# A change to a kernel

A Trainium2 kernel in raw Bass. Each change is traced through the code before it is run; then its result is given, and at the end why.

## The inputs

From the reference program:

~~~python
D_MODEL = 1024
BATCH = 1
SEQ = 512
DEPTH = 2
HEAD_DIM = 64
MLA_HEADS = 8
MLA_NOPE = 64
MLA_ROPE = 32
MLA_V = 64
MLA_Q_LORA = 384
MLA_KV_LORA = 256
ROPE_THETA = 10000.0
SWA_HEADS = 8
SWA_KV_HEADS = 2
SWA_WINDOW = 128
REL_BUCKETS = 32
REL_MAX_DIST = 128
FOX_HEADS = 16
D_FF = 4 * D_MODEL
D_PLE = 256
BLOCK_Q = 128
DN_ALPHA = (2 * DEPTH) ** 0.25
DN_BETA = (8 * DEPTH) ** -0.25
NORM_EPS = 1e-5
NEG_INF = -1e30
N_EVEN = (DEPTH + 1) // 2
N_ODD = DEPTH // 2
EVEN_SPLIT = (MLA_Q_LORA, MLA_KV_LORA, MLA_ROPE, SWA_HEADS * HEAD_DIM,
              SWA_KV_HEADS * HEAD_DIM, SWA_KV_HEADS * HEAD_DIM)
EVEN_IN = MLA_Q_LORA + MLA_KV_LORA + MLA_ROPE + (SWA_HEADS + 2 * SWA_KV_HEADS) * HEAD_DIM
EVEN_MIX = MLA_HEADS * MLA_V + SWA_HEADS * HEAD_DIM
ODD_SPLIT = (FOX_HEADS * HEAD_DIM, FOX_HEADS * HEAD_DIM, FOX_HEADS * HEAD_DIM, FOX_HEADS)
ODD_IN = 3 * FOX_HEADS * HEAD_DIM + FOX_HEADS
ODD_MIX = FOX_HEADS * HEAD_DIM
DEPTH_2 = 1
GLA_HEADS = 4
GLA_DK = 64
def setup_inputs(seed=0):
    out = dict(first_inputs(seed))
    for name, value in second_inputs(seed + 1).items():
        if name != "x":
            out[name + "_2"] = value
    return out
def setup_inputs(seed=0):
    import zlib
    import numpy as np
    out = dict(_drawn_inputs(seed))
    spreads = {}
    factors = {'ev_q_norm': 8.0,
     'ev_kv_norm': 8.0,
     'ev_sinks': 32.602,
     'ple_b_gate': 7.487,
     'b_gate_2': 8.0,
     'gla_norm_g_2': 7.882,
     'norm2_g_2': 4.797,
     'norm_f_g_2': 22.575,
     'rel_bias': 3.003}
    for name, (base, spread) in spreads.items():
        noise = np.random.default_rng([zlib.crc32(name.encode()), seed]).standard_normal(out[name].shape)
        drawn = base * np.exp(spread * noise) if base else spread * noise
        out[name] = __import__('jax').numpy.asarray(drawn.astype(out[name].dtype))
    for name, factor in factors.items():
        out[name] = (out[name] * factor).astype(out[name].dtype)
    return out
~~~

## The kernel

This version passes the check below. Parts that the changes do not touch are left out, as marked.

~~~python
from contextlib import ExitStack
import numpy as np
import concourse.bass as bass
from concourse import mybir
F32 = mybir.dt.float32
F32R = mybir.dt.float32r
ALU = mybir.AluOpType
ACT = mybir.ActivationFunctionType
P = 128
S = 512
T = S // P
D = 1024
# ... lines 13 to 16 left out
WS = 2
DEPTH = 2
ALPHA = (2 * DEPTH) ** 0.25
LN_EPS, RMS_EPS = 1e-5, 1e-6
BIG = 1e30
HD = 64
MLA_H, SWA_H, FOX_H = 8, 8, 16
ROPE = 32
MLA_SCALE = (HD + ROPE) ** -0.5
Q_LORA, KV_LORA = 384, 256
BUCKETS, MAX_DIST, WINDOW = 32, 128, 128
D_FF, D_FF2 = 4096, 2816
HT_TILES = D_FF // P
PLE_K = 2
GLA_H, DK, DV, GCH = 4, 64, 128, 64
NCH = S // GCH
RANK = 16
GATE_NORM = 16.0
STAGES = [("cq", 4), ("ckv", 4), ("qs", 4), ("kn", 1), ("uq", 3), ("vm", 1), ("out0", 8),
          ("up0", 32), ("down0", 32), ("ple0", 10),
          ("fox", 24), ("out1", 8), ("up1", 32), ("down1", 32), ("ple1", 10),
          ("gla", 24), ("out2", 8), ("ffn", 44), ("down2", 22)]
FIRST, CHUNKS = {}, 0
for _name, _n in STAGES:
    FIRST[_name] = CHUNKS
    CHUNKS += _n
CAUSAL_AT = [0, 128, 384, 768]
WINDOW_AT = [0, 128, 384, 640]
CAUSAL_S = [(0, 0), (2, 0), (0, 128), (1, 0)]
WINDOW_S = [(0, 0), (0, 128), (1, 0), (1, 256)]
CAUSAL_ORDER = [(3, 1), (0, 3), (2, 3), (1, 4)]
WINDOW_ORDER = [(0, 2), (1, 2), (2, 4), (3, 4)]
CAUSAL_T = [0, 512, 1024, 896]
WINDOW_T = [0, 256, 512, 768]
LATENTS = (3, 4, 0, 1, 2)
CONST_ALL = 16 * 10
E_FIRST = 6
E_FOX = 12
FOX0 = 16
SPLIT_K = 3
HALVES = (slice(0, S // 2), slice(S // 2, S))
def ready_parts(b, k, half):
    base = KD + (KD + SPLIT_K) * b
    return base + (half * SPLIT_K + k + 1 if k < SPLIT_K else SPLIT_K + k + 1)
def kind_of(h):
    return "mla" if h < MLA_H else "swa" if h < FOX0 else "fox"
def block_order(kind):
    return WINDOW_ORDER if kind == "swa" else CAUSAL_ORDER
def item_slot(h):
    return h % 2 if h < MLA_H else h // 2 % 2
def prob_slots(h):
    return 3 if h < FOX0 else 4
def staged_count(h):
    if h < MLA_H:
        return h
    pair = (h - MLA_H) // 2
    if h < FOX0:
        return MLA_H + 1 + (0, 2, 3, 4)[pair]
    return MLA_H + 5 + 2 * ((h - FOX0) // 2 + 1)
# ... lines 76 to 81 stand in the diff
    j = (h - MLA_H) // 2
    return j + 4 * (h % 2)
def out_tile(h):
    return h // 2 if h < FOX0 else (h - FOX0) // 2
class Order:
    def __init__(self, engine, sem):
        self.engine, self.sem, self.n, self.extra = engine, sem, 0, 0
    def __call__(self, instruction):
        self.n += 1
        instruction.then_inc(self.sem, 1)
        self.engine.wait_ge(self.sem, self.n + self.extra)
    def mark(self, instruction):
        self.n += 1
        instruction.then_inc(self.sem, 1)
    def settled(self):
        self.engine.wait_ge(self.sem, self.n + self.extra)
    def stand(self):
        self.n += 1
        self.engine.sem_inc(self.sem, 1)
def over_chunks(engine, a, b, body):
    n = (b - a) // RAW
    if n > 1:
        with engine.Fori(0, n) as i:
            for j in range(a, a + RAW):
                body(i, j)
    elif n:
        for j in range(a, a + RAW):
            body(0, j)
    for j in range(a + n * RAW, b):
        body(0, j)
def program(nc, d, out):
    ctx = ExitStack()
    with ctx:
        def sb(name, shape, dt=F32, at=ctx):
            return at.enter_context(nc.sbuf_tensor(name, shape, dt))
        def sem(name):
            return ctx.enter_context(nc.semaphore(name))
        X = sb("X", [P, T, D])
        XTH = sb("XTH", [P, KD, S], F32R)
        XTL = sb("XTL", [P, KD, S], F32R)
        RW = sb("RW", [P, RAW, CHUNK])
        WH = sb("WH", [P, WS, CHUNK], F32R)
        WL = sb("WL", [P, WS, CHUNK], F32R)
        IDENT = sb("IDENT", [P, P])
        MASKROW = sb("MASKROW", [P, S])
        CHUNKTRI = sb("CHUNKTRI", [P, P])
        IDENT_R = sb("IDENT_R", [P, P], F32R)
        TRI_R = sb("TRI_R", [P, P], F32R)
        CHUNKTRI_R = sb("CHUNKTRI_R", [P, P], F32R)
        IDLE = sb("IDLE", [P, P], F32R)
        ZERO = sb("ZERO", [P, P], F32R)
        SPARE = sb("SPARE", [P, 64])
        EPS = sb("EPS", [P, 2])
        GAINS = sb("GAINS", [P, 7, KD])
        BIASES = sb("BIASES", [P, 4, KD])
        ONE = sb("ONE", [P, 1])
        MV = sb("MV", [P, T, 2])
        STD = sb("STD", [P, T])
        RSTD = sb("RSTD", [P, T])
# ... lines 141 to 144 left out
        PS = ctx.enter_context(nc.psum_tensor("PS", [P, 8, S], F32))
        PSF = PS[:, :, :].rearrange("p b n -> p (b n)")
# ... lines 147 to 179 left out
        PTH = sb("PTH", [P, 2, 1280], F32R, at=attend)
        PTL = sb("PTL", [P, 2, 1280], F32R, at=attend)
# ... lines 182 to 335 left out
        normed = sem("normalised")
        last_normed = sem("last_normalised")
        turned = sem("probs_turned")
        pt_hi = sem("probs_hi")
        pt_lo = sem("probs_lo")
# ... lines 341 to 404 left out
        def _(sp):
            def load(i, j):
                if j >= RAW:
                    sp.wait_ge(lo_split, j - RAW + 1 + RAW * i)
                sp.dma_start(RW[:, j % RAW, :], d["stream"][RAW * i + j]).then_inc(landed[j % RAW], 16)
            sp.dma_start(RW[:, 0, 0:UNIT], d["stream"][0][:, 0:UNIT]).then_inc(half_landed, 16)
            sp.dma_start(RW[:, 0, UNIT:], d["stream"][0][:, UNIT:]).then_inc(landed[0], 16)
            for j in range(1, RAW):
                if j >= 2:
                    sp.wait_ge(xs_landed[j - 2], 16)
                load(0, j)
            def load_row(h):
                if h == FOX0:
                    sp.wait_ge(rows_stored, 16)
                if h >= FOX0 + 2:
                    sp.wait_ge(masked, 4 * (h - 1))
                src = d["gate_rows"][h - FOX0:h - FOX0 + 1, :].to_broadcast([P, S])
                sp.dma_start(BC[:, h % 2, :], src).then_inc(bc_landed[h % 2], 16)
            over_chunks(sp, RAW, FIRST["fox"] + 19, load)
            load_row(FOX0)
            load_row(FOX0 + 1)
            over_chunks(sp, FIRST["fox"] + 19, FIRST["out1"] + RAW, load)
            for h in range(FOX0 + 2, FOX0 + FOX_H):
                load_row(h)
            over_chunks(sp, FIRST["out1"] + RAW, CHUNKS, load)
            ends = [(t, slice(0, D)) for t in range(T - 1)] + [(T - 1, half) for half in OUT_HALVES]
            for j, (t, w) in enumerate(ends):
                sp.wait_ge(y_ready, Y_BASE[7] + j + 1)
                sp.dma_start(out[:, t, w], X[:, t, w]).then_inc(out_stored, 16)
            sp.wait_ge(out_stored, 16 * len(ends))
        @block.gpsimd
        def _(pool):
            own = Order(pool, pool_own)
            def cut(i, j, b=None):
                pool.wait_ge(landed[j % RAW], 16 * (j // RAW + 1) + 16 * i)
                if j >= WS:
                    pool.wait_ge(chunk_used, j - WS + 1 + RAW * i)
                pool.sem_inc(hi_split, 1)
                pool.tensor_scalar(WH[:, j % WS, :], RW[:, j % RAW, :], 1.0, 1.0,
                                   ALU.mult, ALU.mult).then_inc(hi_split, 1)
                pool.wait_ge(hi_split, 2 * (j + 1) + 2 * RAW * i)
                if b is not None:
                    pool.wait_ge(xt_ready, ready_parts(b, SPLIT_K - 1, 0))
                pool.tensor_tensor(WL[:, j % WS, :], RW[:, j % RAW, :], WH[:, j % WS, :].bitcast(F32),
                                   ALU.subtract).then_inc(lo_split, 1)
            def stage(hi, lo, src, done):
                own(pool.tensor_scalar(hi, src, 1.0, 1.0, ALU.mult, ALU.mult))
                pool.tensor_tensor(lo, src, hi.bitcast(F32), ALU.subtract).then_inc(done, 1)
            def stage_mla(h):
                s = h % 2
                stage(AQH[0:96, s, :], AQL[0:96, s, :], QM[0:96, h, :], staged)
            def stage_pair(s, q, k):
                stage(AQH[:, s, :], AQL[:, s, :], q, staged)
                stage(AKH[:, s, :], AKL[:, s, :], k, staged)
            def stage_queries(s, q):
                stage(AQH[:, s, :], AQL[:, s, :], q, staged)
            def stage_values(s, v):
                stage(AVH[:, s, :, :], AVL[:, s, :, :], v, vstaged)
            def normalise(h):
                kind, s = kind_of(h), h % prob_slots(h)
                pool.wait_ge(summed, h + 1)
                at = (WINDOW_AT + [896]) if kind == "swa" else (CAUSAL_AT + [1280])
# ... lines 467 to 472 stand in the diff
                w = slice(UNIT * half, UNIT * (half + 1))
                pool.wait_ge(here, 16)
                pool.tensor_scalar(WH[:, 0, w], RW[:, 0, w], 1.0, 1.0, ALU.mult, ALU.mult).then_inc(hi_split, 1)
                pool.wait_ge(hi_split, half + 1)
                pool.tensor_tensor(WL[:, 0, w], RW[:, 0, w], WH[:, 0, w].bitcast(F32),
                                   ALU.subtract).then_inc(done, 1)
            cut(0, 1)
            pool.wait_ge(hi_split, 6)
            pool.tensor_tensor(WL[:, 0, :], RW[:, 2, :], WH[:, 0, :].bitcast(F32),
                               ALU.subtract).then_inc(lo_split, 1)
            cut(0, 3)
            over_chunks(pool, RAW, FIRST["out0"], cut)
            pool.wait_ge(plain_out, 4)
            pool.wait_ge(first_staged, 1)
            stage_mla(1)
            pool.wait_ge(plain_out, 5)
            stage_values(0, VM[:, :, 0:P])
            normalise(0)
            pool.wait_ge(scored, 4)
            pool.wait_ge(queries_summed, 1)
            stage_mla(2)
            for s in range(15):
                h = s + 3
                if h < MLA_H:
                    pool.wait_ge(scored, 4 * (h - 1))
                    if h == 4:
                        pool.wait_ge(evac, E_FIRST)
                    stage_mla(h)
                    if h == 3:
                        cut(0, FIRST["out0"])
                elif h % 2 == 0 and h < FOX0:
                    pool.wait_ge(scored, 28 if h == MLA_H else 4 * (h - 2))
                    if h < MLA_H + 4:
                        stage_pair(h // 2 % 2, QS[:, (h - MLA_H) // 2, :], KS[:, :])
                    else:
                        stage_queries(h // 2 % 2, QS[:, (h - MLA_H) // 2, :])
                normalise(s + 1)
                p = (s + 1) // 2
                if s % 2 and p < 6:
                    if p >= 2:
                        pool.wait_ge(o_ready, 2 * p - 2)
                    stage_values(p % 2, VM[:, :, p * P:(p + 1) * P] if p < 4 else VS[:, :, :])
            c = FIRST["fox"] + 16
            def cut_stages(a, ends, z):
                for b, name in ends:
                    over_chunks(pool, a, FIRST[name] + 1, cut)
                    cut(0, FIRST[name] + 1, b)
                    a = FIRST[name] + 2
                over_chunks(pool, a, z, cut)
            cut_stages(FIRST["out0"] + WS - 1, ((0, "up0"), (1, "ple0"), (2, "fox")), c + 3)
            pool.wait_ge(evac, E_FOX - 3)
            stage(AQH[:, 0, :], AQL[:, 0, :], QF[:, 0, :], staged)
            cut(0, c + 3)
            stage(AKH[:, 0, :], AKL[:, 0, :], KF[:, 0, :], staged)
            cut(0, c + 4)
            stage(AQH[:, 1, :], AQL[:, 1, :], QF[:, 1, :], staged)
            cut(0, c + 5)
            stage(AKH[:, 1, :], AKL[:, 1, :], KF[:, 1, :], staged)
# ... lines 531 to 549 left out
        def _(pe):
# ... lines 551 to 594 left out
            def features(c, bank, r=0, freed=None, steps=None):
                columns, k_tiles = (0, P, 2 * P, 3 * P), KD
                for k in range(k_tiles):
# ... lines 598 to 600 left out
                    for m, col in enumerate(columns):
# ... lines 602 to 642 left out
            def wide_end(c, a, b, parts_ready=None):
                chunk(c)
                for t in (0, 1):
                    wide_tile(t, c, *a, False, False)
                if parts_ready:
                    pe.wait_ge(hs_ready, parts_ready)
                for t in range(T):
                    if t >= 2:
                        x = wide_tile(t, c, *a, False, False)
                        if t == T - 1:
                            x.then_inc(chunk_used, 1)
                    if t == 0:
                        h, l = b
                        pe.wait_ge(hi_split, 2 * (c + 2))
                        for n in range(2):
                            w = slice(UNIT * n, UNIT * (n + 1))
                            mm(PS[:, n, :], h[:, 0:P], WH[:, (c + 1) % WS, w], False, False)
                            mm(PS[:, n, :], l[:, 0:P], WH[:, (c + 1) % WS, w], False, False)
                        chunk(c + 1)
                        for n in range(2):
                            w = slice(UNIT * n, UNIT * (n + 1))
                            x = mm(PS[:, n, :], h[:, 0:P], WL[:, (c + 1) % WS, w], False, True)
                    else:
                        x = wide_tile(t, c + 1, *b, False, True)
                    x.then_inc(*((tile_done, 1) if t < T - 1 else (chunk_used, 1)))
            def outward(c, heads):
                for k in range(KD - 2):
                    wide(c + k, 0, XTH[:, k, :], XTL[:, k, :], k == 0,
                         late=(o_lo, heads) if k == 0 else None)
                wide_end(c + KD - 2, *((XTH[:, k, :], XTL[:, k, :]) for k in (KD - 2, KD - 1)))
            def qk(h):
                kind, s = kind_of(h), item_slot(h)
                if h:
                    pe.wait_ge(staged, staged_count(h))
                else:
                    pe.wait_ge(first_staged, 1)
                    pe.wait_ge(keys_lo, 4)
                if h:
                    pe.wait_ge(masked, 4 * h)
                a = 0 if kind == "mla" else HD * (h % 2)
                rows = slice(a, a + (96 if kind == "mla" else HD))
                for step, (i, _) in enumerate(block_order(kind)):
                    k0 = max(0, i - 1) * P if kind == "swa" else 0
                    n = (i + 1) * P - k0
                    bank, col = (WINDOW_S if kind == "swa" else CAUSAL_S)[i]
                    q = slice(i * P, (i + 1) * P)
                    o = PS[:, bank, col:col + n]
                    if kind == "mla":
                        kh, kl = KMH[rows, h, 0:n], key_lo(h)[rows, 0, 0:n]
                    else:
                        kh, kl = AKH[rows, s, k0:k0 + n], AKL[rows, s, k0:k0 + n]
                    x = mm3(o, AQH[rows, s, q], AQL[rows, s, q], kh, kl, True, kind != "fox")
                    if kind != "fox":
                        x.then_inc(scored, 1)
                    elif step % 2:
                        for j, _ in CAUSAL_ORDER[step - 1:step + 1]:
                            bank, col = CAUSAL_S[j]
                            diagonal = slice(col + j * P, col + (j + 1) * P)
                            x = mm(PS[:, bank, diagonal], IDENT_R[:, :], TRI_R[:, :], False, True)
# ... lines 702 to 717 stand in the diff
                        x = pe.transpose(PSF[:, o:o + P], probs(h)[:, p:p + P], IDENT[:, :])
                x.then_inc(turned, 1)
# ... lines 720 to 737 stand in the diff
                                PTH[:, s, p], PTL[:, s, p], kb == 0, kb == 3)
                x.then_inc(o_ready, 1)
            def attend(first):
                last = first + 15
                if first == 0:
                    occupy(3, 8)
                for h in range(first, last + 1):
                    if h + 2 <= last:
                        qk(h + 2)
                    if h == FOX0:
                        pe.wait_ge(evac, E_FOX)
                    elif h == 0:
                        pe.wait_ge(plain_out, 6)
                        pe.wait_ge(late_rotated, 1)
                    if h == first + 1:
                        if first == 0:
                            pe.wait_ge(plain_out, 7)
                            pe.wait_ge(evac, 5)
                        occupy(7, 5)
                    turn(h)
                    if h > first:
                        pv(h - 1)
                pv(last)
            def turn_tile(b, t):
                add, kind, n = BOUND[b]
                if kind and t < T - 1:
                    pe.wait_ge(centred, 3 * n + t + 1)
                elif kind:
                    pe.wait_ge(last_centred, n + 1)
                else:
                    pe.wait_ge(y_ready, Y_BASE[b] + t + 1)
                if not add and t == 0:
                    pe.wait_ge(emb_z, 16 if kind else 8)
                elif not add and t >= 2:
                    pe.wait_ge(yt_copied, 5 * b + t - 1)
                src = YN[:, t, :] if kind == "rms" else X[:, t, :]
                for k in range(KD):
                    o = turned_at(b, t) + P * k
                    x = pe.transpose(PSF[:, o:o + P], src[:, k * P:(k + 1) * P], IDENT[:, :])
                x.then_inc(x_turned, 1)
            def boundary(b, c, embed=None):
                add, kind, n = BOUND[b]
                if kind and not add:
                    pe.wait_ge(emb_z, 16)
                    occupy(4, 8)
                    pe.wait_ge(var_ready, 4 * n + T)
                    for bank in range(T):
                        clear(bank)
                turn_tile(b, 0)
                turn_tile(b, 1)
                if embed:
                    pe.wait_ge(yt_copied, 5 * b + 1)
                    embed(0)
                    embed(1)
                    turn_tile(b, 2)
                    pe.wait_ge(yt_copied, 5 * b + 2)
                    embed(2)
                    turn_tile(b, T - 1)
# ... lines 796 to 1102 left out
            def gates(_):
                pe.wait_ge(gla_prep, 2)
                for t in range(T):
                    x = mm(PSF[:, 2 * P * t:2 * P * (t + 1)], PAT[0:RANK + 1, t * P:(t + 1) * P],
# ... lines 1107 to 1196 left out
        def _(ve):
            own = Order(ve, ve_own)
            M, A, SUB, MAX, MIN = ALU.mult, ALU.add, ALU.subtract, ALU.max, ALU.min
# ... lines 1200 to 1206 left out
            for k in range(2):
                ve.wait_ge(xt_hi, k + 1)
                ve.tensor_tensor(XTL[:, k, :], XS[:, k, :], XTH[:, k, :].bitcast(F32), SUB).then_inc(xt_ready, 1)
            for j in range(1, 4):
                w = slice(2 * j, 2 * j + 2)
                ve.wait_ge(xt_hi, j + 2)
                ve.tensor_tensor(XTL[:, w, :], XS[:, w, :], XTH[:, w, :].bitcast(F32), SUB).then_inc(xt_ready, 2)
# ... lines 1214 to 1254 left out
            for n, f in enumerate(LATENTS):
# ... lines 1256 to 1260 left out
                ve.scalar_tensor_tensor(CTL[:, f, :], PS[:, 2 + n, :], GAIN[:, f:f + 1],
                                        CTH[:, f, :].bitcast(F32), M, SUB).then_inc(lat_lo, 1)
            ve.wait_ge(k_turned_hi, 1)
            ve.tensor_tensor(key_lo(0)[HD:96, 0, :], ROT[HD:96, 2, :], KMH[HD:96, 0, :].bitcast(F32),
                             SUB).then_inc(k_turned_lo, 1)
            for e in range(2):
                ve.wait_ge(plain_out, 1 + e)
                for m in range(0, T, 2):
                    h = 2 * m + e
                    ve.tensor_tensor(key_lo(h, 3)[0:HD, 0::2, :], PS[HD * e:HD * (e + 1), m:m + 2, :],
                                     KMH[0:HD, h:h + 3:2, :].bitcast(F32), SUB).then_inc(keys_lo, 1)
# ... lines 1272 to 1274 left out
            def rope(h, n, done):
                b, hs = slice(4 + h % 4, 4 + h % 4 + n), slice(h, h + n)
                own.mark(ve.scalar_tensor_tensor(turned_part(h, n), PS[96:P, b, :], -MLA_SCALE,
                                                 spread(rope_s, n), M, M))
                ve.scalar_tensor_tensor(QM[HD:96, hs, :], PS[HD:96, b, :], -MLA_SCALE, spread(rope_k, n),
                                        M, M).then_inc(done, 1)
                own.settled()
            def rope_sum(h, n):
                q = QM[HD:96, h:h + n, :]
                return ve.tensor_tensor(q, q, turned_part(h, n), A)
            ve.wait_ge(queries_out, 1)
            ve.wait_ge(k_turned_lo, 1)
            rope(0, 4, evac)
            ve.wait_ge(evac, 4)
            own(rope_sum(0, 2))
            ve.wait_ge(plain_out, 4)
            own(ve.tensor_copy(AQH[0:96, 0, :], QM[0:96, 0, :]))
            ve.tensor_tensor(AQL[0:96, 0, :], QM[0:96, 0, :], AQH[0:96, 0, :].bitcast(F32),
                             SUB).then_inc(first_staged, 1)
            rope_sum(2, 2).then_inc(queries_summed, 1)
            ve.wait_ge(queries_summed, 1)
            def sums(h):
                kind, s = kind_of(h), h % prob_slots(h)
                ve.wait_ge(expd, 4 * (h + 1))
                if kind == "swa":
                    ve.wait_ge(sunk, h - 7)
                    own(ve.tensor_tensor(SM[:, s, :], SM[:, s, :], ES[:, s, :], A))
                ve.reciprocal(SM[:, s, :], SM[:, s, :]).then_inc(summed, 1)
            def mask(h):
                kind, s = kind_of(h), h % prob_slots(h)
                if h >= FOX0 + 4:
                    ve.wait_ge(turned, h - 3)
                elif h >= 3:
                    ve.wait_ge(turned, min(h - 2, FOX0))
                if kind == "fox":
                    ve.wait_ge(bc_landed[h % 2], 16 * ((h - FOX0) // 2 + 1))
                for i, in_bank in block_order(kind):
                    n = min(i + 1, 2) * P if kind == "swa" else (i + 1) * P
                    at = (WINDOW_AT if kind == "swa" else CAUSAL_AT)[i]
                    bank, col = (WINDOW_S if kind == "swa" else CAUSAL_S)[i]
                    init = 3e38
                    if kind == "mla":
                        other = MASKROW[:, S - n:S]
                    elif kind == "swa":
                        g = swa_head(h)
                        other, init = BIAS[:, g, 2 * P - n:2 * P], NSINK[:, g:g + 1]
                    else:
                        other = BC[:, h % 2, 0:n]
                    ve.wait_ge(scored, 4 * h + in_bank)
                    x = ve.tensor_tensor_reduce(out=probs(h)[:, at:at + n], in0=PS[:, bank, col:col + n],
                                                in1=other, scale=1.0, scalar=init, op0=A, op1=MIN,
                                                accum_out=MN[:, s, i:i + 1])
                    x.then_inc(masked, 1)
            def exp_bias(h):
                if h >= FOX0:
                    s = h % prob_slots(h)
                    ve.wait_ge(masked, 4 * (h + 1))
                    cq = CTOK[:, :, h - FOX0:h - FOX0 + 1]
                    nb, mn = (v[:, s, :].unsqueeze(2) for v in (NB, MN))
# ... lines 1334 to 1343 stand in the diff
                ve.tensor_tensor(XTL[rows, tile, :], PS[rows, 6 + h % 2, :],
                                 XTH[rows, tile, :].bitcast(F32), SUB).then_inc(o_lo, 1)
            def attend(first):
                last = first + 15
                mask(first)
                exp_bias(first)
                if first == 0:
                    sums(first)
                    ve.wait_ge(chunk_used, FIRST["out0"])
                    rope(4, 2, late_rotated)
                mask(first + 1)
                exp_bias(first + 1)
                if first == 0:
                    rope(6, 2, evac)
                    ve.wait_ge(evac, 5)
                else:
                    sums(first)
                for h in range(first, last + 1):
                    early = h + 1 < MLA_H or h + 2 >= last
                    if early and h < last:
                        sums(h + 1)
                    if h + 2 <= last:
                        mask(h + 2)
                        exp_bias(h + 2)
                    if not early:
                        sums(h + 1)
                    if h >= first + 2:
                        out_lo(h - 2)
                    probs_lo(h)
                    if h == 0:
                        ve.wait_ge(late_rotated, 1)
                        rope_sum(4, 4).then_inc(evac, 1)
                        ve.wait_ge(evac, E_FIRST)
                out_lo(last - 1)
                out_lo(last)
            attend(0)
            added = [0]
            def affine(n, t):
                if t < T - 1:
                    ve.wait_ge(centred, 3 * n + t + 1)
                else:
                    ve.wait_ge(last_centred, n + 1)
                own(ve.tensor_tensor(X[:, t, :], X[:, t, :], G[:, 0, :], M))
                ve.tensor_tensor(X[:, t, :], X[:, t, :], G[:, 1, :], A).then_inc(y_ready, 1)
            def boundary(b, end, embedding_layer=None):
                add, kind, n = BOUND[b]
                layer = kind == "layer"
                def residual(t):
                    if add:
                        if t < T - 1:
                            ve.wait_ge(tile_done, 3 * added[0] + t + 1)
                        else:
                            ve.wait_ge(chunk_used, end)
                        a = ALPHA if layer else 1.0
                        if layer:
                            sums = PSF[:, D * t:D * (t + 1)]
                            own(ve.scalar_tensor_tensor(sums, X[:, t, :], a, sums, M, A,
                                                        accum_out=MV[:, t, 0:1]))
                            ve.tensor_scalar(MV[:, t, 0:1], MV[:, t, 0:1], -1.0 / D, None,
                                             M).then_inc(var_ready, 1)
                        else:
                            ve.scalar_tensor_tensor(X[:, t, :], X[:, t, :], a, PSF[:, D * t:D * (t + 1)],
# ... lines 1406 to 1410 left out
                def normed_tile(t):
                    x, scale_t, done = X[:, t, :], RSTD[:, t:t + 1], last_centred if t == T - 1 else centred
                    if layer:
                        ve.tensor_scalar(x, PSF[:, D * t:D * (t + 1)], MV[:, t, 0:1], scale_t,
# ... lines 1415 to 1424 left out
                if embedding_layer is not None:
                    ve.wait_ge(emb_hi, embedding_layer + 1)
                    ve.tensor_tensor(EL[:, :, :], ER[:, :, :], EH[:, :, :].bitcast(F32), SUB).then_inc(emb_ready, 1)
                def split(k, ts=slice(0, S)):
# ... lines 1429 to 1435 left out
                    ve.tensor_tensor(XTL[:, k, ts], y, XTH[:, k, ts].bitcast(F32), SUB).then_inc(xt_ready, 1)
# ... lines 1437 to 1509 left out
            def split_tile(k, r=0):
                h = HT[:, k + 2 * r, :]
                own(ve.tensor_copy(HSH[:, k % 2, :], h))
                ve.tensor_tensor(HSL[:, k % 2, :], h, HSH[:, k % 2, :].bitcast(F32), SUB).then_inc(hs_ready, 1)
# ... lines 1514 to 1568 left out
            def pad_parts(hi, lo, src, done):
# ... lines 1570 to 1572 left out
                ve.tensor_tensor(lo[:, :, 0:RANK], src[:, :, :], hi[:, :, 0:RANK].bitcast(F32), SUB).then_inc(done, 1)
# ... lines 1574 to 1586 left out
            ve.scalar_tensor_tensor(LF[:, :], LZ[:, :], 0.0, LA[:, :], MIN, SUB).then_inc(gates_log, 1)
# ... lines 1588 to 1622 left out
            own(ve.tensor_copy(gl, PSF[:, 0:T * 2 * P]))
# ... lines 1624 to 1627 left out
            ve.tensor_tensor(VL[:, :, :], PS[:, 4:8, :], VH[:, :, :].bitcast(F32), SUB).then_inc(evac, 1)
            ve.wait_ge(gla_act, 1)
            own(ve.scalar_tensor_tensor(gl, gl, 0.0, ga, MIN, SUB))
            own(ve.tensor_scalar(gl, gl, 1.0 / GATE_NORM, None, M))
            own(ve.tensor_copy(GLH[:, :, :], GL[:, :, :]))
            ve.tensor_tensor(GLL[:, :, :], GL[:, :, :], GLH[:, :, :].bitcast(F32), SUB).then_inc(gla_prep, 1)
# ... lines 1634 to 1637 left out
            ve.tensor_tensor(by_chunk(KK[:, :, :]), ends.to_broadcast([P, 2, NCH, GCH]),
                             by_chunk(BT[:, :, :]), SUB).then_inc(gla_prep, 1)
            for n, (o, src) in enumerate(((QI, QG), (KI, KG))):
# ... lines 1641 to 1643 left out
            def operands(t):
# ... lines 1645 to 1647 left out
                ve.tensor_tensor(KIL[:, :, :], KI[:, :, w], KIH[:, :, :].bitcast(F32), SUB)
                ve.tensor_tensor(QIL[:, :, :], QI[:, :, w], QIH[:, :, :].bitcast(F32), SUB).then_inc(gla_ops, 1)
            def cut_scores(t):
# ... lines 1651 to 1658 left out
                ve.tensor_tensor(KTL[:, :], PS[:, 5, 2 * P:4 * P], KTH[:, :].bitcast(F32), SUB)
                own.settled()
                ve.tensor_tensor(SML[:, :], SMF[:, :], SMH[:, :].bitcast(F32), SUB).then_inc(gla_cut, 1)
                if t < T - 1:
                    ve.wait_ge(gla_parts, t + 1)
            def states(t):
                ve.wait_ge(gla_kv, t + 1)
                for e in range(2):
                    own(ve.tensor_copy(STH[:, e, :, :], ST[:, :, :]))
                    x = ve.tensor_tensor(STL[:, e, :, :], ST[:, :, :], STH[:, e, :, :].bitcast(F32), SUB)
# ... lines 1669 to 1698 left out
            def output_lo(t):
                ve.wait_ge(gla_hi, t + 1)
                w = slice(t * P, (t + 1) * P)
                ve.tensor_tensor(OL[:, :, w], PS[:, turned_bank(t), :].rearrange("p (f n) -> p f n", f=4),
                                 OH[:, :, w].bitcast(F32), SUB).then_inc(out_cut, 1)
# ... lines 1704 to 1724 left out
            def conv_low(f):
                ve.wait_ge(conv_hi, f + 1)
                ve.tensor_tensor(XTL[:, 4 + f, :], CV[:, f, :], XTH[:, 4 + f, :].bitcast(F32), SUB).then_inc(conv_lo, 1)
# ... lines 1728 to 1742 left out
        def _(act):
# ... lines 1744 to 1752 left out
            for k, here in enumerate((xs_half, xs_landed[0])):
                act.wait_ge(here, 16)
                act.copy(XTH[:, k, :], XS[:, k, :]).then_inc(xt_hi, 1)
            for j in range(1, 4):
                w = slice(2 * j, 2 * j + 2)
                act.wait_ge(xs_landed[j], 16)
                act.copy(XTH[:, w, :], XS[:, w, :]).then_inc(xt_hi, 1)
# ... lines 1760 to 1762 left out
            act.copy(WH[:, 0, :], RW[:, 2, :]).then_inc(hi_split, 2)
            load(ONEHOT[:, :], d["onehot"], const_landed)
            load(REL[:, :], d["rel"], const_landed)
            load(IDENT[:, :], d["ident"], const_landed)
            load(MASKROW[:, :], d["maskrow"], const_landed)
            load(CHUNKTRI[:, :], d["chunktri"], const_landed)
            load(ROPET[:, :], d["rope"], const_landed)
            load(GAIN[:, :], d["gains"], const_landed)
            load(GAINS[:, :, :], d["gain_cols"], const_landed)
            load(BIASES[:, :, :], d["bias_cols"], const_landed)
            load(SINK[:, :], d["sinks"].to_broadcast([P, SWA_H]), const_landed)
            load(X[:, :, :], d["x"], x_landed)
            act.wait_ge(bias_out, 4)
            act.dma_start(d["bias_rows"], QM[:, :, 0:3 * P]).then_inc(bias_stored, 16)
            act.wait_ge(bias_stored, 16)
            load(BIAS[:, :, :], d["bias_skew"], bias_landed)
            act.wait_ge(k_rotated, 1)
            act.copy(KMH[HD:96, 0, :], ROT[HD:96, 2, :]).then_inc(k_turned_hi, 1)
            act.wait_ge(lat_sq, 1)
            act.activation(CSTD[:, :], CMV[:, :, 1], F.Sqrt, bias=EPS[:, 0:1]).then_inc(lat_std, 1)
            def spread_key(o, i, n):
                return act.copy(o, i.bitcast(F32).unsqueeze(1).to_broadcast([96 - HD, n, S]))
            act.wait_ge(k_turned_hi, 1)
            spread_key(KMH[HD:96, 1:, :], KMH[HD:96, 0, :], MLA_H - 1)
            for n, f in enumerate(LATENTS):
                act.wait_ge(lat_turned, n + 1)
                act.activation(CTH[:, f, :], PS[:, 2 + n, :], F.Copy, scale=GAIN[:, f:f + 1]).then_inc(lat_hi, 1)
            act.wait_ge(chunk_used, FIRST["uq"])
            for e in range(2):
                act.copy(KMH[0:HD, e::2, :], PS[HD * e:HD * (e + 1), 0:4, :]).then_inc(plain_out, 1)
            act.wait_ge(k_turned_lo, 1)
            spread_key(XTH[HD:96, T + 1:, :], key_lo(0)[HD:96, 0, :], T - 1)
            spread_key(XTL[HD:96, T:, :], key_lo(0)[HD:96, 0, :], T).then_inc(plain_out, 1)
            def queries(h, n):
                b = slice(4 + h % 4, 4 + h % 4 + n)
                act.activation(QM[0:HD, h:h + n, :], PS[0:HD, b, :], F.Copy, scale=-MLA_SCALE).then_inc(plain_out, 1)
            act.wait_ge(queries_out, 1)
            queries(0, 4)
            act.wait_ge(values_out, 1)
            act.copy(VM[:, :, :], PS[:, 0:4, :]).then_inc(plain_out, 1)
            def exps(h):
                kind, s = kind_of(h), h % prob_slots(h)
                at = (WINDOW_AT + [896]) if kind == "swa" else (CAUSAL_AT + [1280])
                bias = NB if kind == "fox" else MN
                if kind == "fox":
                    act.wait_ge(biased, h + 1 - FOX0)
                for done, (i, _) in enumerate(block_order(kind)):
                    if kind != "fox":
                        act.wait_ge(masked, 4 * h + done + 1)
                    p = probs(h)[:, at[i]:at[i + 1]]
                    act.activation(p, p, F.Exp, bias=bias[:, s, i:i + 1], scale=-1.0,
                                   accum_out=SM[:, s, i:i + 1]).then_inc(expd, 1)
                if kind == "swa":
                    g = swa_head(h)
                    act.activation(ES[:, s, :], MN[:, s, :], F.Exp, bias=SINK[:, g:g + 1]).then_inc(sunk, 1)
            def normalise_last(h):
                if h < MLA_H:
                    act.wait_ge(summed, h + 1)
                    p = probs(h)[:, CAUSAL_AT[T - 1]:1280]
# ... lines 1822 to 1832 stand in the diff
                act.copy(XTH[rows, tile, :], PS[rows, 6 + h % 2, :]).then_inc(o_hi, 1)
            def attend(first):
                last = first + 15
                exps(first)
                if first == 0:
                    normalise_last(first)
                    act.wait_ge(chunk_used, FIRST["out0"])
                    queries(4, 2)
                exps(first + 1)
                if first == 0:
                    queries(6, 2)
                else:
                    act.wait_ge(chunk_used, FIRST["fox"] + 24)
                    act.copy(VF[:, :, UNIT:], PS[:, 4:8, :]).then_inc(evac, 1)
                for h in range(first, last + 1):
                    if h >= first + 2:
                        out_hi(h - 2)
                    normalise_last(h + 1)
                    probs_hi(h)
                    if h + 2 <= last:
                        exps(h + 2)
                out_hi(last - 1)
                out_hi(last)
            attend(0)
            def vectors(b):
                n = BOUND[b][2]
                load(G[:, 0, :], d["gain_rows"][n:n + 1, :].to_broadcast([P, D]), vec_landed)
                if BOUND[b][1] == "layer":
                    load(G[:, 1, :], d["bias_vecs"][n:n + 1, :].to_broadcast([P, D]), vec_landed)
            def boundary(b):
                add, kind, n = BOUND[b]
                layer = kind == "layer"
                def deviation(t):
                    act.wait_ge(var_ready, 4 * n + t + 1)
                    if layer:
                        own(act.activation(YN[:, t, :], PSF[:, D * t:D * (t + 1)], F.Square,
                                           bias=MV[:, t, 0:1], accum_out=MV[:, t, 1:2]))
                    else:
                        own(act.activation(YN[:, t, :], X[:, t, :], F.Square, accum_out=MV[:, t, 1:2]))
                    act.activation(STD[:, t:t + 1], MV[:, t, 1:2], F.Sqrt, scale=1.0 / D,
                                   bias=EPS[:, 0 if layer else 1:1 if layer else 2]).then_inc(std_ready, 1)
                def copy_out(t, ks=slice(0, KD)):
                    act.wait_ge(x_turned, 4 * b + t + 1)
                    o = turned_at(b, t)
                    src = PSF[:, o:o + D].rearrange("p (k n) -> p k n", k=KD)
                    act.copy(YT[:, ks, t * P:(t + 1) * P], src[:, ks, :]).then_inc(yt_copied, 1)
                def features_ready(k, ts=slice(0, S)):
                    y = YT[:, k, ts]
                    if layer:
                        x = act.activation(y, y, F.Identity, bias=BIASES[:, n, k:k + 1],
                                           scale=GAINS[:, n, k:k + 1])
                    else:
                        x = act.activation(y, y, F.Copy, scale=GAINS[:, n, k:k + 1])
                    if k >= SPLIT_K:
                        own(x)
                        x = act.copy(XTH[:, k, ts], y)
                    x.then_inc(yt_ready, 1)
                if kind and b in (0, 3, 5, 7):
                    act.activation(SPARE[:, 0:1], EPS[:, 0:1], F.Sqrt)
# ... lines 1892 to 1917 left out
            def embedding_inputs(layer, tiles_split):
# ... lines 1919 to 1922 left out
                act.copy(EH[:, :, :], ER[:, :, :]).then_inc(emb_hi, 1)
# ... lines 1924 to 1973 left out
            def copy_banks(o, chunks):
                act.wait_ge(chunk_used, chunks)
                for m in range(4):
                    act.copy(o[:, m, :], PS[:, m, :]).then_inc(mix_out, 1)
            def query_parts(t):
# ... lines 1979 to 1981 left out
                for e in range(2):
                    k = slice(GCH * e, GCH * (e + 1))
                    act.copy(QEH[:, e, :, k], QIH[:, :, k].bitcast(F32))
                    x = act.copy(QEL[:, e, :, k], QIL[:, :, k].bitcast(F32))
                x.then_inc(gla_parts, 1)
            def output_out(t):
                act.wait_ge(gla_out, t + 1)
                act.copy(OT[:, t, :], PS[:, 6, :]).then_inc(out_copied, 1)
# ... lines 1990 to 1992 left out
            def output_hi(t):
                act.wait_ge(out_turned, t + 1)
                act.copy(OH[:, :, t * P:(t + 1) * P],
# ... lines 1996 to 2019 left out
            for f in range(T):
                act.wait_ge(conv_done, f + 1)
                act.copy(XTH[:, 4 + f, :], CV[:, f, :]).then_inc(conv_hi, 1)
# ... lines 2023 to 2136 left out
~~~

## The check

Each version is built for the chip and then run in the instruction-level simulator with its race detector on. The run must end, and the outputs must be finite and agree with the reference within bounds. A version can fail by a data race, a semaphore race, a deadlock, NaN or inf, wrong values, a read of memory that it has not written, or a refusal by the build. The simulator fills memory that was never written with NaN and refuses most reads of bytes that still belong to an earlier tile.

## Change 1, to the kernel above

~~~diff
--- before.py
+++ after.py
@@ -76,6 +76,15 @@
 def vstaged_count(h):
     pair = h // 2
     return min(pair + 1, 6) if h < FOX0 else pair - 1
+def closes(h):
+    return h % 16 == 15
+def normed_count(h, i):
+    return h + 1 + 3 * (h // 16) + (i if closes(h) else 0)
+def parts_count(h, part):
+    return h + 1 + h // 16 + (part if closes(h) else 0)
+def turned_parts(h):
+    n = 896 if kind_of(h) == "swa" else 1280
+    return [(0, S), (S, n)] if closes(h) else [(0, n)]
 def turned_col(h):
     return 0 if h % 16 == 14 else 3 * S
 def swa_head(h):
@@ -467,6 +476,8 @@
                 for i in range(T - 1 if kind == "mla" else T):
                     p = probs(h)[:, at[i]:at[i + 1]]
                     x = pool.tensor_scalar(p, p, SM[:, s, i:i + 1], 1.0, ALU.mult, ALU.mult)
+                    if closes(h) and i < T - 1:
+                        x.then_inc(normed, 1)
                 x.then_inc(normed, 1)
             own(pool.memset(ONE[:, :], 1.0))
             for half, (here, done) in enumerate(((half_landed, half_lo), (landed[0], lo_split))):
@@ -702,16 +713,18 @@
                             x.then_inc(scored, 1)
             def turn(h):
                 window = kind_of(h) == "swa"
-                pe.wait_ge(normed, h + 1)
+                pe.wait_ge(normed, normed_count(h, 0))
                 if h < MLA_H:
                     pe.wait_ge(last_normed, h + 1)
                 if h % 16 == 14:
                     pe.wait_ge(masked, 4 * (h + 2))
                 elif h:
-                    pe.wait_ge(pt_lo, h - 1 if h % 16 == 15 else h)
+                    pe.wait_ge(pt_lo, parts_count(h - 2, 0) if closes(h) else parts_count(h - 1, 1))
                 at, to = (WINDOW_AT, WINDOW_T) if window else (CAUSAL_AT, CAUSAL_T)
                 for i in range(T):
                     k0 = max(0, i - 1) if window else 0
+                    if i and closes(h):
+                        pe.wait_ge(normed, normed_count(h, i))
                     for kb in range(k0, i + 1):
                         o = turned_col(h) + to[kb] + P * (i - kb)
                         p = at[i] + P * (kb - k0)
@@ -720,18 +733,22 @@
             def pv(h):
                 window = kind_of(h) == "swa"
                 s, v, bank = h % 2, h // 2 % 2, 6 + h % 2
-                pe.wait_ge(pt_lo, h + 1)
+                pe.wait_ge(pt_lo, parts_count(h, 0))
                 pe.wait_ge(vstaged, vstaged_count(h))
                 if h >= 2:
                     pe.wait_ge(o_lo, h - 1)
                 if window:
                     for kb in (0, 2, 1, 3):
+                        if kb == 2 and closes(h):
+                            pe.wait_ge(pt_lo, parts_count(h, 1))
                         n = min(2, T - kb) * P
                         p = slice(WINDOW_T[kb], WINDOW_T[kb] + n)
                         x = mm3(PS[:, bank, kb * P:kb * P + n], AVH[:, v, kb, :], AVL[:, v, kb, :],
                                 PTH[:, s, p], PTL[:, s, p], kb == 0, kb == 3)
                 else:
                     for kb in range(T):
+                        if kb == 1 and closes(h):
+                            pe.wait_ge(pt_lo, parts_count(h, 1))
                         n = S - kb * P
                         p = slice(CAUSAL_T[kb], CAUSAL_T[kb] + n)
                         x = mm3(PS[:, bank, kb * P:S], AVH[:, v, kb, :], AVL[:, v, kb, :],
@@ -1334,10 +1351,11 @@
                     own(ve.tensor_tensor(nb, mn, cq, SUB))
                     ve.tensor_tensor(nb, nb, cq, A).then_inc(biased, 1)
             def probs_lo(h):
-                n = 896 if kind_of(h) == "swa" else 1280
-                ve.wait_ge(pt_hi, h + 1)
-                ve.tensor_tensor(PTL[:, h % 2, 0:n], PSF[:, turned_col(h):turned_col(h) + n],
-                                 PTH[:, h % 2, 0:n].bitcast(F32), SUB).then_inc(pt_lo, 1)
+                o = turned_col(h)
+                for part, (a, n) in enumerate(turned_parts(h)):
+                    ve.wait_ge(pt_hi, parts_count(h, part))
+                    ve.tensor_tensor(PTL[:, h % 2, a:n], PSF[:, o + a:o + n],
+                                     PTH[:, h % 2, a:n].bitcast(F32), SUB).then_inc(pt_lo, 1)
             def out_lo(h):
                 rows, tile = slice(HD * (h % 2), HD * (h % 2 + 1)), out_tile(h)
                 ve.wait_ge(o_hi, h + 1)
@@ -1822,11 +1840,12 @@
                     act.activation(p, p, F.Copy,
                                    scale=SM[:, h % prob_slots(h), T - 1:T]).then_inc(last_normed, 1)
             def probs_hi(h):
-                n = 896 if kind_of(h) == "swa" else 1280
+                o = turned_col(h)
                 act.wait_ge(turned, h + 1)
                 if h >= 2:
                     act.wait_ge(o_ready, h - 1)
-                act.copy(PTH[:, h % 2, 0:n], PSF[:, turned_col(h):turned_col(h) + n]).then_inc(pt_hi, 1)
+                for a, n in turned_parts(h):
+                    act.copy(PTH[:, h % 2, a:n], PSF[:, o + a:o + n]).then_inc(pt_hi, 1)
             def out_hi(h):
                 rows, tile = slice(HD * (h % 2), HD * (h % 2 + 1)), out_tile(h)
                 act.wait_ge(o_ready, h + 1)
~~~

### Trace

1. Hunks in order.
 - Helpers: `closes` (true for h = 15 and 31), `normed_count`, `parts_count` and `turned_parts`.
 - `normalise` on the Pool queue: extra increments of `normed` for closing heads.
 - `turn` on PE: a new wait count for `normed`, a new `pt_lo` count, and a wait per block i.
 - `pv` on PE: new `pt_lo` counts, with a second wait at kb 2 (window) or kb 1 (causal).
 - `probs_lo` on Vector: one or two subtractions into PTL, each with a `pt_hi` wait and a `pt_lo` increment.
 - `probs_hi` on Scalar: one or two copies into PTH, each incrementing `pt_hi`.
 - Memory touched: probs, PTH, PTL and PSUM columns from `turned_col(h)`. No allocation changes.

2. Does the `normed` producer match its count? Heads 15 (swa) and 31 (fox) are not mla, so `range(T - 1 if kind == "mla" else T)` runs i = 0..3. Blocks 0, 1 and 2 increment inside the loop, and block 3 through the trailing `x.then_inc(normed, 1)`. That is four increments, and no instruction carries two. Running totals: after head 14, 15; head 15 makes 16, 17, 18, 19; head 16 makes 20; head 30 makes 34; head 31 makes 35..38. The formula gives `normed_count(15, i)` = 16 + i, `normed_count(16, 0)` = 17 + 3 = 20, `normed_count(30, 0)` = 34 and `normed_count(31, i)` = 35 + i. Head 0 gives 1. All agree.

3. Does value 16 + i of `normed` really mean block i is finished? In the printed lines only the Pool queue increments it, and the Trainium skill's PSUM page calls that queue strict FIFO. The GPSIMD page adds that completion is joined over all eight cores, so an increment stands for landed data on every partition. The warning there about consecutive Pool instructions concerns Pool reading another core's output; here each block is a separate in-place scale, per partition, and reads nothing from the block before. The consumer is PE behind a semaphore.

4. Does `turn` read only blocks it has waited for? For block i it reads `at[i] + P * (kb - k0)`, kb from k0 to i. Window: i = 0 reads 0..128, i = 1 reads 128..384, i = 2 reads 384..640, i = 3 reads 640..896, exactly the slices `at[i]:at[i+1]`. Causal, head 31: 0..128, 128..384, 384..768, 768..1280. With `if i and closes(h)` preceding the reads of i, and the top wait covering i = 0, each is ordered. PE reads block i while Pool may be scaling block i + 1: the bytes are disjoint.

5. Did the full wait formerly give something that the first-block wait loses? `normalise` begins with `pool.wait_ge(summed, h + 1)`, so even the first increment follows all row sums, hence all four `exps`, hence all masks of that head. The order against earlier PSUM readers of scores is therefore kept. PE writes banks 3 to 5 early; their previous reader is head 13 or 29 (heads 14 and 30 use column 0, banks 0 to 2).

6. Is that reader waited for? The old wait was `h - 1`, i.e. 14 for head 15. The new one is `parts_count(13, 0)` = 14. For head 31: `parts_count(29, 0)` = 29 + 1 + 1 = 31; head 29's subtraction is increment number 31, because head 15 contributed two. Right.

7. `pt_lo` and `pt_hi` totals elsewhere. Head 0: 1. Head 14: 15. Head 15: 16, 17. Head 16: 18. Head 30: 32. Head 31: 33, 34. `parts_count(15, 0)` = 16, part 1 = 17; `parts_count(16, 0)` = 18; `parts_count(31, 0)` = 33, part 1 = 34. `turn(16)` takes the else arm, `parts_count(15, 1)` = 17, so both halves of head 15 are drained before banks 3 and up are reused. `turn(1)` waits `parts_count(0, 1)`, where the part is ignored: 1. `turn(17)` waits 18. Heads 14 and 30 keep the `masked` branch.

8. Do the two parts tile the range? Head 15: `[(0, 512), (512, 896)]`; head 31: `[(0, 512), (512, 1280)]`. Copy and subtraction use the same list with PSUM offset `o + a`, o = 1536. Part 0 is all of bank 3; part 1 is bank 4, plus the first half of bank 5 for head 31. Together they equal the old single range, with the same dtypes and engines.

9. Could the new overlap collide in PSUM? Scalar may copy part 1 (banks 4 and 5) while Vector subtracts part 0 (bank 3). Vector starts part 1 only after `pt_hi` reaches the second count, when Scalar's copy has finished. `pv(15)` writes bank 6 + 1 = 7 meanwhile, and Scalar's later `out_hi(14)` reads bank 6. No bank has two engines at once; the boundary at 512 columns is exactly one 2 KiB bank.

10. Does `pv` read a part too early? Window order (0, 2, 1, 3): kb 0 reads columns 0..256 (part 0); kb 2 reads 512..768 and comes just after the inserted wait for 17; kb 1 reads 256..512; kb 3 reads 768..896, both after that wait. The placement at kb 2, not kb 1, matches the unusual order. Causal: kb 0 reads 0..512; kb 1 reads 512..896, kb 2 1024..1280, kb 3 896..1024, all after the wait at kb 1. The accumulation flags `kb == 0` and `kb == 3` stay, and a wait between matmuls does not disturb the group in bank 7.

11. Overwrite of PTH and PTL. Both copies of head 15 follow `act.wait_ge(o_ready, h - 1)` = 14, so `pv(13)`, the last user of slot 1, has completed. Vector's PTL writes follow through `pt_hi`.

12. Can the new waits form a cycle? PE blocks inside `turn(15)` on Pool, whose next scales have no wait between them. Scalar needs `turned`, issued on the last transpose as before. Vector needs Scalar, and `pv(15)` needs Vector; `probs_lo(15)` precedes `out_lo(14)` and `out_lo(15)` in program order and does not depend on `pv(15)`. The chain runs one way.

13. Later stages rely on PE having passed full `pt_lo`; `pv(15)` and `pv(31)` still wait 17 and 34 before finishing, so bank reuse by `outward` remains ordered. Every printed waiter of `normed`, `pt_hi` and `pt_lo` is renumbered. Waiters on the left-out lines cannot be checked.

14. Weighing: no count, range or bank is found wrong. The riskiest new access is the kb 2 read of PTL columns 512..768 in `pv(15)`, closed by `pe.wait_ge(pt_lo, parts_count(h, 1))` placed before it. The forecast is a pass.

Verdict before the run: it passes the check (chance of passing: 95 in 100).

### Result

The version passed the check. It also gave the right result on a Trainium2 chip.

## Why change 1 passed

A near version failed with a data race:

~~~text
PsumBankConflict: PSUM bank conflict (core 0): DVE READ(PS) and the earlier Activation READ(PS) both use PSUM bank 3, partitions 0-31, and nothing orders them: the earlier instruction is Activation instruction #151 and engine DVE is only synchronized with Activation instructions through #150.
Prior Instruction I-11335 : ACT TensorCopy out=[dt.float32r@PTH_set+1536:[[2560, 128], [1, 640]]] in=[dt.float32@PS_set+1792:[[4096, 128], [1, 640]]]  update:S[probs_hi]++1
[cut]
~~~

From that version to this one:

~~~diff
--- before.py
+++ after.py
@@ -83,9 +83,7 @@
 def parts_count(h, part):
     return h + 1 + h // 16 + (part if closes(h) else 0)
-def first_part(h):
-    return WINDOW_T[1] if kind_of(h) == "swa" else CAUSAL_T[1]
 def turned_parts(h):
     n = 896 if kind_of(h) == "swa" else 1280
-    return [(0, first_part(h)), (first_part(h), n)] if closes(h) else [(0, n)]
+    return [(0, S), (S, n)] if closes(h) else [(0, n)]
 def turned_col(h):
     return 0 if h % 16 == 14 else 3 * S
~~~

The place most easily broken is the overlap that the split creates: Scalar may copy part 1 of head 15 while Vector subtracts part 0, because `probs_lo` waits only for `parts_count(h, part)`. What keeps it right is `return [(0, S), (S, n)] if closes(h) else [(0, n)]`. With `turned_col(15)` = 1536, part 0 is columns 1536 to 2047, all of PSUM bank 3, and part 1 is columns 2048 to 2431, in bank 4. The engines then share no bank.

The near version cut at `first_part(h)`, which is `WINDOW_T[1]` = 256 for the swa head 15. Part 1 was then 640 columns from 1792: 256 in bank 3 and 384 in bank 4. The message shows exactly that copy, `PS_set+1792` with count 640 into `PTH_set+1536` (slot 1, 1280 + 256), against a DVE read of bank 3. DVE was synchronised only through Activation #150, likely the part 0 copy. Head 31 was cut at `CAUSAL_T[1]` = 512 in both versions.

The deciding rule is in the Trainium skill's PSUM page and in the message: two engines may not touch one bank and quadrant at once, two reads included, even on disjoint columns. That page reports a hardware error and mostly wrong data for such reads. The near version on a chip: not run.

The trace in hindsight. Step 9 decided it, together with step 8: part 0 fills bank 3, part 1 starts in bank 4, and "the boundary at 512 columns is exactly one 2 KiB bank". That is the property the near version lacked. Recounted: `normed` 16 to 19 for head 15 and 35 to 38 for head 31; `pt_lo` 16, 17 and 33, 34; `parts_count(29, 0)` = 31; the window and causal slices. Step 13 left open any waiter of these semaphores on left-out lines; the simulator pass settles that for the checker, and the chip run gave the right result. Step 14 named the `pv(15)` read as riskiest, though the near version broke at the bank overlap that step 9 had closed.

To carry over. When one PSUM copy and its follower on another engine are split into parts that may overlap, check that the cut falls on a 2 KiB bank boundary for every head shape; disjoint columns are not enough, even for two reads.
